# A change to a kernel

A Trainium2 kernel in Tile. Each change is traced through the code before it is run; then its result is given, and at the end why.

## The inputs

From the reference program:

~~~python
D_MODEL = 1024
BATCH = 1
SEQ = 512
DEPTH = 1
DEC_BATCH = 8
DEC_SEQ = 1
PAST_LEN = 4096
PAGE_SIZE = 128
W_A = D_MODEL
N_BLOCKS_A = 8
BLK_A = W_A // N_BLOCKS_A
CONV_A = 4
LRU_C = 8.0
W_B = D_MODEL // 2
CONV_B = 31
W_C = D_MODEL // 2
GS_C = 16
G_C = W_C // GS_C
P_C = 64
N_BRANCH = 3
IN_W = W_A + 2 * W_B + W_C + N_BRANCH * D_MODEL
D_FF = int(math.ceil(8 * D_MODEL / 3 / 256) * 256)
EPS = 1e-6
kernel_name = 'hybrid_rglru_conformer_s5_step'
~~~

## The kernel

This version passes the check below. Parts that the changes do not touch are left out, as marked.

~~~python
import math
from contextlib import ExitStack
import concourse.bass as bass
from concourse import mybir
from concourse.masks import make_identity
from concourse._compat import with_exitstack
F32 = mybir.dt.float32
F32R = mybir.dt.float32r
I32 = mybir.dt.int32
AF = mybir.ActivationFunctionType
ALU = mybir.AluOpType
PSUM = bass.MemoryType.PSUM
DRAM = bass.MemoryType.DRAM
PE = mybir.EngineType.PE
P = 128
NT = 520
HN = 260
EPS = 1e-6
DFF = 2816
ON_POOL = set("""
ac.0 ac.4 ac.6 ac.7 caz.0 caz.1 caz.2 eb.1 ebz.0 ebz.1 ebz.2 ebz.3 hs.0 hs.2 hs.3 hs.4 hs.5 hs.6 hs.7 rho.2
rot.1 rot.2 rot.3 unrot.3 w.glu.0 w.glu.1 w.glu.3 w.in.10 w.in.12 w.in.2 w.in.21 w.in.23 w.in.26 w.in.31 w.in.35
w.in.37 w.in.38 w.in.39 w.in.4 w.in.40 w.in.7 w.in.8 w.w_pa.1 w.w_pa.3 w.w_pa.4 w.w_pa.5 w.w_pa.7 w.w_pb.1
w.w_pb.2 w.w_pb.5 w.w_pb.7 w.w_pc.0 w.w_pc.2 w.w_pc.3 w.w_pc.5 w.w_pc.6 w.w_pc.7 wrg.6 ya.1 ya.2 yg.0 yg.3
""".split())
ON_DVE = set("""
ca.2 ca.3 wt.0 wt.1 wt.3
""".split())
ORDER = """
bs b0.0 cp.0 as b0.1 ct s0 cp.1 ap b1.0 cr.0 b0.2 b1.1 cd.0 cq.1 ci.0 cr.1 b0.3 b1.3 cm.0 cq.0 ci.1 a.0 a.1 a.2
ac.0 cd.1 cp.2 co.0 cq.2 ac.1 cm.1 a.3 cr.2 ag.0 co.1 cd.2 ag.1 ac.2 ar.0 b1.2 ci.2 a.4 a.5 ac.3 cm.2 cp.3 gc.0
gc.1 cr.3 co.2 cd.3 ag.2 cq.3 cm.3 ci.3 ag.3 bc.0 ac.4 ar.1 gc.2 gc.3 ac.5 a.6 co.3 ag.4 ag.5 bc.1 ar.2 a.7 bc.2
gc.4 bc.3 gelu gc.5 ac.6 gc.6 ag.6 glu.0 glu.1 gc.7 ac.7 glu.2 glu.3 ga.0 ag.7 ar.3 asp pc.0 ga.1 pc.1 pc.2 pc.3
pc.4 pc.5 ga.2 ga.3 ga.4 pc.6 pc.7 ga.5 gb.0 lnp pa.0 pa.1 gb.1 pa.2 pa.3 pa.4 ga.6 pa.5 ga.7 pa.6 ln1 gb.2 gb.3
ln2 pa.7 ln3 gb.4 gb.5 pb.0 pb.1 gb.6 gb.7 pb.2 pb.3 pb.4 pb.5 pb.6 pb.7
"""
@with_exitstack
def hybrid_step(ctx: ExitStack, tc, a, o):
    nc = tc.nc
    V, S, G, T, Y = nc.vector, nc.scalar, nc.gpsimd, nc.tensor, nc.sync
    cst = ctx.enter_context(tc.tile_pool(name="cst", bufs=1))
    wp = ctx.enter_context(tc.tile_pool(name="wp", bufs=2))
    qp = ctx.enter_context(tc.tile_pool(name="qp", bufs=11))
    hp = ctx.enter_context(tc.tile_pool(name="hp", bufs=8))
    tp = ctx.enter_context(tc.tile_pool(name="tp", bufs=17))
    dr = ctx.enter_context(tc.tile_pool(name="dr", bufs=1, space=DRAM))
    pmm = ctx.enter_context(tc.tile_pool(name="pmm", bufs=3, space=PSUM))
    pms = ctx.enter_context(tc.tile_pool(name="pms", bufs=2, space=PSUM))
    ctx.enter_context(tc.manual_schedule(engines={PE}))
    def eng(key):
        return G if key in ON_POOL else V
    uid = [0]
    def nm(s):
        uid[0] += 1
        return f"{s}_{uid[0]}"
    def qt(shape, dt=F32):
        return qp.tile(shape, dt, tag="q", name=nm("q"))
    def ht(shape, dt=F32):
        return hp.tile(shape, dt, tag="h", name=nm("h"))
    def tt(shape=(P, NT), dt=F32):
        return tp.tile(list(shape), dt, tag="t", name=nm("t"))
    def mm():
        return pmm.tile([P, 2, 512], F32, tag="mm", name=nm("mm"))
    def ms(shape=(P, 512)):
        return pms.tile(list(shape), F32, tag="ms", name=nm("ms"))
    def hv(t):
        return t.rearrange("p (h n) -> p h n", h=2)
    def pv(t):
        return hv(t)[:, :, 0:256]
    def sv(t):
        return hv(t)[:, :, 256:HN]
    def ev(ps):
        return ps[:, :, 0:HN]
    def evp(ps):
        return ps[:, :, 0:256]
    def evs(ps):
        return ps[:, :, 256:HN]
    def b3(x, n):
        return x.unsqueeze(2).to_broadcast([x.shape[0], x.shape[1], n])
    NOSYNC = mybir.DependencyInfo(mybir.DependencyClass.NoSync, mybir.DependencyReason.DATA)
    last_tab = [None, None]
    def after(ins, name):
        if name is not None:
            tc.add_manual_dep(ins.ins, name, NOSYNC)
        return ins.ins.name
    SETS = {AF.Sqrt: "sqrt_and_others", AF.Sin: "silu_and_others", AF.Silu: "silu_and_others", AF.Exp: "exp_and_others",
            AF.Sigmoid: "sigmoid_and_others", AF.Tanh: "sigmoid_and_others",
            AF.Gelu_apprx_tanh: "gelu_apprx_tanh_and_others"}
    def table(func):
        if SETS[func] != last_tab[1]:
            last_tab[0] = after(S.preload_act_table_set(SETS[func]), last_tab[0])
            last_tab[1] = SETS[func]
    def tact(out, x, func, **kw):
        table(func)
        last_tab[0] = after(S.activation(out, x, func, **kw), last_tab[0])
    ident = cst.tile([P, P], F32, name="ident")
    make_identity(nc, ident)
    eps_t = cst.tile([P, 1], F32, name="eps_t")
    V.memset(eps_t, EPS)
    zero_t = cst.tile([P, 1], F32, name="zero_t")
    V.memset(zero_t, 0.0)
    table(AF.Sqrt)
    vrow = tt([P, 2, P])
    VB = {}
    at = 0
    srow = cst.tile([48, P], F32, name="srow")
    ldt = cst.tile([48, 2], F32, name="ldt")
    def vload(names, eng):
        nonlocal at
        for name in names:
            src = a[name][0]
            src = (src.rearrange("k (t p) -> (k t) p", p=P) if name.startswith("w_conv") else
                   src.rearrange("(t p) -> t p", p=P))
            VB[name] = at
            eng.dma_start(vrow[at:at + src.shape[0], 1, :], src)
            at += src.shape[0]
    xin = [qt([P, 2, 1024]) for _ in range(2)]
    xs_in = ht([8, 1024])
    for t in range(4):
        Y.dma_start(xin[t // 2][:, t % 2, :], a["x_prompt"][0, t * P:(t + 1) * P, :])
        if t == 0:
            vload(("g_mix",), Y)
        elif t == 1:
            Y.dma_start(xs_in, a["x_sample"][:, 0, :])
    G.dma_start(ldt[32:48, :], a["log_dt"][0].rearrange("(s q) -> s q", q=2))
    G.dma_start(srow[0:16, :], a["lam_re"][0].rearrange("(s q) p -> s (q p)", q=2))
    G.dma_start(srow[16:32, :], a["lam_im"][0].rearrange("(s q) p -> s (q p)", q=2))
    braw = tt([P, 2, 16, 16])
    craw = tt([P, 2, 2, P])
    cfm_rows = [tt([120, 512]) for _ in range(2)]
    lru_rows = tt([96, 2, P])
    h_rows = tt([64, P])
    s0_rows = tt([P, 2, P])
    def loads_g():
        seq("g", G.dma_start(vrow[0:124, 0, :], a["w_dw_b"][0].rearrange("k (t p) -> (k t) p", p=P)))
        seq("g", G.dma_start(vrow[124:128, 0, :], a["b_dw_b"][0].rearrange("(t p) -> t p", p=P)))
        for ri, n in enumerate(("b_ssm_re", "b_ssm_im")):
            Y.dma_start(braw[:, ri], a[n][0].rearrange("(s q) p c -> (q p) s c", q=2))
        for ri, n in enumerate(("c_ssm_re", "c_ssm_im")):
            for hf in range(2):
                for q in range(2):
                    Y.dma_start(craw[:, ri, hf, q * 64:(q + 1) * 64],
                                a[n][0].rearrange("(h s q) c p -> h q s c p", h=2, q=2)[hf, q])
        for i in range(2):
            seq("g", G.dma_start(cfm_rows[i], a["state_cfm_conv"][0, 4 * i:4 * i + 4].rearrange("b k c -> (b k) c")))
    def loads_y():
        vload(("b_conv_a", "w_conv_a", "b_rg", "b_ig", "lam_a", "ln_g_b", "ln_b_b", "d_ssm", "b_glu_c", "b_gate",
               "g_ffn"), Y)
        for i in range(2):
            Y.dma_start(lru_rows[:, i, :],
                        a["state_lru_conv"][0, 4 * i:4 * i + 4].rearrange("b k (t p) -> (b k t) p", p=P))
        Y.dma_start(h_rows, a["state_lru_h"][0].rearrange("b (t p) -> (b t) p", p=P))
        for ri, n in enumerate(("state_ssm_re", "state_ssm_im")):
            Y.dma_start(s0_rows[:, ri, :], a[n][0].rearrange("b (s q) p -> (b s) (q p)", q=2))
    def wload(src, c0, nk, ncol, k0=0, nd=1):
        raw = wp.tile([P, nk, ncol], F32, tag="wraw", name=nm("wraw"), bufs=2)
        st = nk // nd
        for d in range(nd):
            Y.dma_start(raw[:, d * st:(d + 1) * st, :],
                        src[(k0 + d * st) * P:(k0 + (d + 1) * st) * P, c0:c0 + ncol].rearrange("(k p) c -> p k c", p=P))
        return raw
    def wsplit(raw, nk, e, dst=None):
        hi, lo = dst or (wp.tile([P, nk, P], F32R, tag="whi", name=nm("whi")),
                         wp.tile([P, nk, P], F32R, tag="wlo", name=nm("wlo")))
        S.activation(hi, raw, AF.Copy)
        e.tensor_tensor(lo, raw, hi.bitcast(F32), op=ALU.subtract)
        return hi, lo
    pend = {}
    def wcol(src, key, c, nk, k0=0, pair=True, dst=None):
        with tc.high_priority():
            e = eng(f"w.{key}.{c}")
            if not pair:
                return wsplit(wload(src, c * P, nk, P, k0), nk, e, dst)
            if (key, c) not in pend:
                raw = wload(src, c * P, nk, 2 * P, k0)
                pend[(key, c)] = raw[:, :, 0:P]
                pend[(key, c + 1)] = raw[:, :, P:2 * P]
            return wsplit(pend.pop((key, c)), nk, e)
    def prod(ps, w, xk, first=True, last=True):
        hi, lo = w
        n = len(xk)
        for k, (xh, xl) in enumerate(xk):
            prod1(ps, hi[:, k, :], lo[:, k, :], xh, xl, first and k == 0, last and k == n - 1)
    def prod1(ps, wh, wl, xh, xl, first, last):
        for i, (w, x) in enumerate(((wh, xh), (wh, xl), (wl, xh))):
            for h in range(2):
                T.matmul(ps[:, h, 0:HN], w, x[:, h * HN:(h + 1) * HN], start=first and i == 0, stop=last and i == 2)
    def split(src, hi, lo, e=V):
        S.activation(hi, src, AF.Copy)
        e.tensor_tensor(lo, src, hi.bitcast(F32), op=ALU.subtract)
    chain = {}
    def seq(key, ins):
        chain[key] = after(ins, chain.get(key))
    def exp_acc(out, x, shape, sl, E=V):
        k, xx, r, p = (cst.tile(shape, F32, name=nm("ex"))[sl] for _ in range(4))
        ki = cst.tile(shape, I32, name=nm("ei"))[sl]
        MG = 12582912.0
# ... lines 198 to 222 left out
    dts = cst.tile([48, 2], F32, name="dts")
    seq("g", exp_acc(dts[row], ldt[row], [48, 2], row, G))
    seq("g", G.tensor_copy(srow[row, :].rearrange("s (q p) -> s q p", q=2), b3(dts[row], 64)))
    ss = cst.tile([P, 6], F32, name="ss")
    V.memset(ss, 1.0)
    junk = {e: ht([P, 1024]) for e in "sv"}
    def sumsq(e, x, dst):
        jk = junk[e][0:x.shape[0], 0:x.shape[1]]
        seq(e, S.activation(jk, x, AF.Square, accum_out=dst) if e == "s" else
            V.scalar_tensor_tensor(jk, x, 1.0, x, op0=ALU.mult, op1=ALU.mult, accum_out=dst))
    vec = cst.tile([P, 2, P], F32, name="vec")
    def vec_t():
        ps = ms((P, 2, P))
        T.transpose(ps[:, 1, 0:at], vrow[0:at, 1, :], ident[0:at, 0:at])
        T.transpose(ps[:, 0, :], vrow[:, 0, :], ident)
        V.tensor_copy(vec[:, 1, 0:at], ps[:, 1, 0:at])
        V.tensor_copy(vec[:, 0, :], ps[:, 0, :])
    def vb(name, i):
        return vec[:, 1, VB[name] + i:VB[name] + i + 1]
    def wdw(k, t):
        return vec[:, 0, k * 4 + t:k * 4 + t + 1]
    xT_d = dr.tile([P, 8, NT], F32, name="xT_d")
    hh = [qt([P, 4, NT], F32R) for _ in range(2)]
    hl = [qt([P, 4, NT], F32R) for _ in range(2)]
    hx = [(hh[k // 4][:, k % 4, :], hl[k // 4][:, k % 4, :]) for k in range(8)]
    w_in = a["w_in"][0]
# ... lines 249 to 251 left out
    uc_w += [tuple(wp.tile([P, 8, P], F32R, tag=tag, name=nm(tag)) for tag in ("whi", "wlo")) for _ in range(2)]
    def uc_hi(c, d):
        sl = slice(4 * d, 4 * d + 4)
        seq("s", S.activation(uc_w[c][0][:, sl], uc_raw[c // 2][:, sl, (c % 2) * P:(c % 2 + 1) * P], AF.Copy))
    def uc_lo(c, d, e="g", n=4, at=0):
        sl = slice(4 * d + at, 4 * d + at + n)
        seq(e, {"g": G, "v": V}[e].tensor_tensor(
            uc_w[c][1][:, sl], uc_raw[c // 2][:, sl, (c % 2) * P:(c % 2 + 1) * P], uc_w[c][0][:, sl].bitcast(F32),
            op=ALU.subtract))
    def halves(x):
        return x.rearrange("p (h n) -> p h n", h=2)
# ... lines 263 to 266 left out
    def x_in(k, t):
        dst = ph4[t // 2][:, k, t % 2 * P:t % 2 * P + P] if k < 4 else psk[k][:, t * P:(t + 1) * P]
        T.transpose(dst, xin[t // 2][:, t % 2, k * P:(k + 1) * P], ident)
    xsT = cst.tile([P, 64], F32, name="xsT")
    hs_t = tt([P, 8, 8])
    xT = [qt([P, 4, NT]) for _ in range(2)]
    gmx = cst.tile([P, 8], F32, name="gmx")
    rstd = cst.tile([P, 5], F32, name="rstd")
    R = tt()
    psr = {}
    hf = {}
    def rstd_of(sl):
        last_tab[0] = chain["s"]
        tact(rstd[:, sl], ss[:, sl], AF.Sqrt, bias=eps_t, scale=1.0 / 1024)
        chain["s"] = last_tab[0]
        seq("v", V.reciprocal(rstd[:, sl], rstd[:, sl]))
    RS = (0, 1, 3, 4)
    def rstd_t(h):
        psr[h] = ms()
        for i in range(2):
            c = RS[2 * h + i]
            T.transpose(psr[h][:, i * P:(i + 1) * P], rstd[:, c:c + 1].to_broadcast([P, P]), ident)
        if h == 0:
            T.transpose(psr[0][:, 256:264], rstd[0:8, 2:3].to_broadcast([8, P]), ident[0:8, 0:8])
    def x_copy4(h, k, e):
        dst, src = xT[0][:, k:k + 2, h * HN:h * HN + 256], ph4[h][:, k:k + 2, :]
        seq(e, S.activation(dst, src, AF.Copy) if e == "s" else V.tensor_copy(dst, src))
    def x_copy(k, e):
        xk = pv(xT[k // 4][:, k % 4, :])
        seq(e, S.activation(xk, halves(psk[k]), AF.Copy) if e == "s" else V.tensor_copy(xk, halves(psk[k])))
    def x_store(i):
        Y.dma_start(xT_d[:, 4 * i:4 * i + 4, :], xT[i])
    def x_h(k, h=None):
        if k not in hf:
            hf[k] = tt()
            rs = halves(psr[0][:, 256:264]) if h == 0 else sv(R)
            seq("v", V.tensor_tensor(sv(hf[k]), halves(hs_t[:, k]), rs, op=ALU.mult))
        if h is None:
            out, x, r = pv(hf[k]), pv(xT[k // 4][:, k % 4, :]), pv(R)
        else:
            sl = slice(h * HN, h * HN + 256)
            out, x, r = hf[k][:, sl], xT[0][:, k, sl], psr[h][:, 0:256]
        seq("v", V.scalar_tensor_tensor(out, x, gmx[:, k:k + 1], r, op0=ALU.mult, op1=ALU.mult))
    def hsl(h):
        return slice(0, NT) if h is None else slice(h * HN, (h + 1) * HN)
    def x_hi(k, h=None):
        seq("s", S.activation(hx[k][0][:, hsl(h)], hf[k][:, hsl(h)], AF.Copy))
    def x_lo(k, h=None):
        sl = hsl(h)
        seq("v", V.tensor_tensor(hx[k][1][:, sl], hf[k][:, sl], hx[k][0][:, sl].bitcast(F32), op=ALU.subtract))
    def r_copy(h):
        seq("v", V.tensor_copy(R[:, h * HN:h * HN + 256], psr[h][:, 0:256]))
        if h == 0:
            seq("v", V.tensor_copy(sv(R), halves(psr[0][:, 256:264])))
# ... lines 321 to 323 left out
    ps = ms((P, 8))
# ... lines 325 to 372 left out
    def uc_step(c, k, hs=(0, 1)):
        for i in range(3):
            for h in hs:
                T.matmul(uc_ps[c][:, h, 0:HN], uc_w[c][i // 2][:, k, :], hx[k][i % 2][:, h * HN:(h + 1) * HN],
                         start=k == 0 and i == 0, stop=k == 7 and i == 2)
    def two(k, hs=(0, 1)):
        uc_step(0, k, hs)
        uc_step(1, k, hs)
    def x_in4(k):
        psk[k] = ms()
        for t in range(4):
            x_in(k, t)
# ... lines 385 to 402 left out
    x_copy(5, "s")
    uc_ps.append(mm())
    x_h(3, 1)
    x_hi(3, 1)
# ... lines 407 to 451 left out
    sc = cst.tile([P, 48], F32, name="sc")
    ps = ms((P, 48))
# ... lines 454 to 465 left out
    def s16(name, n=16):
        sn[name] = cst.tile([P, n], F32, name="s_" + name)
        return sn[name]
    def tmul(out, x, y):
        V.tensor_tensor(out, x, y, op=ALU.mult)
# ... lines 471 to 475 left out
    MG = 12582912.0
    V.tensor_scalar(n_, th, 1.0 / (2 * math.pi), MG, op0=ALU.mult, op1=ALU.add)
    V.tensor_scalar(n_, n_, MG, None, op0=ALU.subtract)
# ... lines 479 to 485 left out
    sin, cos = s16("sin"), s16("cos")
    tact(sin, r_, AF.Sin, bias=zero_t)
    tact(cos, r_, AF.Sin, bias=zero_t, scale=0.5)
    V.scalar_tensor_tensor(cos, cos, -2.0, cos, op0=ALU.mult, op1=ALU.mult)
    V.tensor_scalar(cos, cos, 1.0, None, op0=ALU.add)
    pw = cst.tile([P, 2, 16, 4], F32, name="pw")
    t1, t2, t3, t4 = s16("t1"), s16("t2"), s16("t3"), s16("t4")
    tmul(pw[:, 0, :, 0], mag, cos)
    tmul(pw[:, 1, :, 0], mag, sin)
    ar, ai = pw[:, 0, :, 0], pw[:, 1, :, 0]
    def cmul(o_r, o_i, xr, xi, yr, yi):
        tmul(t1, xr, yr)
        tmul(t2, xi, yi)
        tmul(t3, xr, yi)
        tmul(t4, xi, yr)
        V.tensor_tensor(o_r, t1, t2, op=ALU.subtract)
        V.tensor_tensor(o_i, t3, t4, op=ALU.add)
    cmul(pw[:, 0, :, 1], pw[:, 1, :, 1], ar, ai, ar, ai)
    cmul(pw[:, 0, :, 2], pw[:, 1, :, 2], pw[:, 0, :, 1], pw[:, 1, :, 1], ar, ai)
    cmul(pw[:, 0, :, 3], pw[:, 1, :, 3], pw[:, 0, :, 1], pw[:, 1, :, 1], pw[:, 0, :, 1], pw[:, 1, :, 1])
    den, am1 = s16("den"), s16("am1")
    qq = cst.tile([P, 2, 16], F32, name="qq")
    tmul(t1, lr, lr)
    tmul(t2, li, li)
    V.tensor_tensor(den, t1, t2, op=ALU.add)
    V.reciprocal(den, den)
    V.tensor_scalar(am1, ar, -1.0, None, op0=ALU.add)
    tmul(t1, am1, lr)
    tmul(t2, ai, li)
    V.tensor_tensor(t1, t1, t2, op=ALU.add)
# ... lines 516 to 518 left out
    V.tensor_tensor(t1, t1, t2, op=ALU.subtract)
    tmul(qq[:, 1], t1, den)
    ph = cst.tile([P, 2, 16], F32, name="ph")
# ... lines 522 to 526 left out
    tmul(rho4, rho4, rho4)
    udein = qt([P, 4, 528])
    def evac_uc(ct, ps):
        d = udein[:, ct, 8:520].rearrange("p (j h m) -> p h j m", j=4, h=2)
        for h in range(2):
            src = ps[:, h, 0:256].rearrange("p (m j) -> p j m", j=4)
            if h == 0:
                S.activation(d[:, h], src, AF.Copy)
            else:
                V.tensor_copy(d[:, h], src)
        S.activation(udein[:, ct, 0:8].rearrange("p (h n) -> p h n", h=2), evs(ps), AF.Copy)
        S.activation(udein[:, ct, 520:528].rearrange("p (h n) -> p h n", h=2), evs(ps), AF.Copy)
    for c in range(3):
        evac_uc(c, uc_ps[c])
    ps = mm()
# ... lines 542 to 544 left out
    ud_d = dr.tile([4, P, 528], F32, name="ud_d")
    for ct in range(4):
        Y.dma_start(ud_d[ct], udein[:, ct, :])
    cstf = qt([P, 2048])
    v1 = cstf[:, 0:512].rearrange("p (r s b) -> p r s b", r=2, s=16)
    cT = cstf[:, 512:1024].rearrange("p (r s c) -> p r s c", r=2, s=16)
    cP = cstf[:, 1024:2048].rearrange("p (r s c) -> p r s c", r=2, s=16)
    v2 = cst.tile([P, 2, 16, 8], F32, name="v2")
    tw = [tt([P, 16, 8]) for _ in range(2)]
    def powers(tab, n, br, bi):
        G.memset(tab[:, 0, :, 0:1], 1.0)
        G.memset(tab[:, 1, :, 0:1], 0.0)
        m = 1
        while m < n:
            xr, xi = tab[:, 0, :, 0:m], tab[:, 1, :, 0:m]
            u, w_ = tw[0][:, :, 0:m], tw[1][:, :, 0:m]
            Br, Bi = b3(br, m), b3(bi, m)
            yr, yi = tab[:, 0, :, m:2 * m], tab[:, 1, :, m:2 * m]
            G.tensor_tensor(u, xr, Br, op=ALU.mult)
# ... lines 564 to 568 left out
            m *= 2
            cmul(br, bi, br, bi, br, bi)
    def unit(r, i):
        tmul(t1, r, r)
        tmul(t2, i, i)
        V.tensor_tensor(t1, t1, t2, op=ALU.add)
        V.tensor_scalar(t1, t1, -0.5, 1.5, op0=ALU.mult, op1=ALU.add)
        tmul(r, r, t1)
        tmul(i, i, t1)
# ... lines 578 to 590 left out
        ps = ms((P, 4, P))
# ... lines 592 to 602 left out
    s0 = cst.tile([P, 2, 16, 8], F32, name="s0")
    def load_s0():
        rows = s0_rows
        ps = ms((P, 2, P))
        for ri in range(2):
            T.transpose(ps[:, ri, :], rows[:, ri, :], ident)
            S.activation(s0[:, ri], ps[:, ri, :].rearrange("p (b s) -> p s b", b=8), AF.Copy)
    mask = cst.tile([P, 32], F32, name="mask")
    V.tensor_reduce(mask, ident.rearrange("p (q c) -> p c q", q=4), axis=mybir.AxisListType.X, op=ALU.add)
    snew = cst.tile([P, 2, 8, 16], F32, name="snew")
    pend_s = cst.tile([P, 2, 16], F32, name="pend_s")
    st_c = {}
    def c_pool(ct):
        d = st_c.setdefault(ct, {})
        E = eng(f"eb.{ct}")
# ... lines 618 to 625 left out
        def pwb(ri, k0, k1):
            x = pw[:, ri, s_, k0:k1]
            return x.unsqueeze(3).to_broadcast([P, 4, k1 - k0, 16])
        def kb(x, k):
            return x.unsqueeze(2).to_broadcast([P, 4, k, 16])
        u, w_ = tt([P, 4, 3, 16]), tt([P, 4, 3, 16])
        def halves(dst, k0, x, y, op):
            for q in range(2):
                pr, cc = slice(64 * q, 64 * q + 64), slice(16 * q, 16 * q + 16)
                E.tensor_tensor(dst[pr, :, k0:, cc], x[pr], y[pr], op=op)
# ... lines 636 to 642 left out
        E = V if f"wt.{ct}" in ON_DVE else G
        wt = d["wt"] = ht([P, 2, 4, P])
        wv = wt.rearrange("p r s (c b) -> p r s c b", b=16)
        def f1(ri):
            return v1[:, ri, s_].unsqueeze(2).to_broadcast([P, 4, 8, 16])
        def f2(ri):
            return v2[:, ri, s_].unsqueeze(3).to_broadcast([P, 4, 8, 16])
# ... lines 650 to 658 left out
        E = eng(f"rho.{ct}")
        E.tensor_copy(rho, b3(rho4[:, s_], P))
        E.memset(rho[:, :, 0:1], 0.0)
    def c_pool2(ct):
        d = st_c[ct]
        s_ = slice(4 * ct, 4 * ct + 4)
        E = V if f"ca.{ct}" in ON_DVE else G
# ... lines 666 to 668 left out
        def pwb(ri):
            return pw[:, ri, s_, :].unsqueeze(3).to_broadcast([P, 4, 4, 16])
        def kb(x):
            return x.unsqueeze(2).to_broadcast([P, 4, 4, 16])
        def halves(dst, x, y, op):
            for q in range(2):
                pr, cc = slice(64 * q, 64 * q + 64), slice(16 * q, 16 * q + 16)
                E.tensor_tensor(dst[pr, :, :, cc], x[pr], y[pr], op=op)
# ... lines 677 to 704 left out
    def c_prod(ct):
        d = st_c[ct]
        eb = d["eb"]
        ps = ms((P, P))
        for ri in range(2):
            for q in range(4):
                T.matmul(ps[32 * q:32 * q + 32, :], cP[:, ri, 4 * ct + q, :], eb[:, ri, q, :], start=ri == 0, stop=ri == 1)
        m3 = tt([P, 96 + P])
        G.memset(m3[:, 0:96], 0.0)
        V.scalar_tensor_tensor(m3[:, 96:128], mask, vb("d_ssm", ct), ps[:, 0:32], op0=ALU.mult, op1=ALU.add)
        S.activation(m3[:, 128:96 + P], ps[:, 32:P], AF.Copy)
        d["m3"] = m3
    def c_shift(ct):
        d = st_c[ct]
        m, m3 = d["m"], d["m3"]
        ps = ms((P, 4, P))
        for j in range(4):
            z = 32 * (3 - j)
            T.transpose(ps[:, j, :], m3[:, 96 - z:96 - z + P], ident)
        S.activation(m, ps, AF.Copy)
    def c_in(ct):
# ... lines 726 to 740 left out
        V.tensor_tensor(m1, m1, m2, op=ALU.add)
        E = eng(f"rot.{ct}")
# ... lines 743 to 752 left out
        E = eng(f"unrot.{ct}")
# ... lines 754 to 757 left out
        for ri in range(2):
            G.memset(cs[:, ri, :, 8:9], 0.0)
            G.tensor_copy(cs[:, ri, :, 0:8], s0[:, ri, s_])
            G.tensor_copy(pend_s[:, ri, s_], cs[:, ri, :, 136])
        p1, p2 = tt([P, 4, 8]), tt([P, 4, 8])
        ar_, ai_ = b3(pw[:, 0, s_, 0], 8), b3(pw[:, 1, s_, 0], 8)
        snv = snew[:, :, :, s_].rearrange("p r b s -> p r s b")
        for ri, op in ((0, ALU.subtract), (1, ALU.add)):
            G.tensor_tensor(p1, ar_, s0[:, ri, s_], op=ALU.mult)
            G.tensor_tensor(p2, ai_, s0[:, 1 - ri, s_], op=ALU.mult)
            G.tensor_tensor(p1, p1, p2, op=op)
            G.tensor_tensor(snv[:, ri], p1, e[:, ri, :, P:136], op=ALU.add)
    yg = {}
    marks = {}
    def h_pairs(n):
        res = []
        for _ in range(n):
            yh, yl = ht([P, 2, NT], F32R), ht([P, 2, NT], F32R)
            res += [(yh[:, i, :], yl[:, i, :]) for i in range(2)]
        return res
    def c_out(ct):
        d = st_c[ct]
        ps = mm()
        for j in range(4):
# ... lines 782 to 784 left out
            for i in range(3):
                for q in range(4):
# ... lines 787 to 790 left out
                    T.matmul(ps[32 * q:32 * q + 32, j // 2, col:col + n], lh, rh, start=i == 0, stop=i == 2)
        y = yg[ct] = udein[:, ct, 0:NT]
        yv = pv(y).rearrange("p h (m j) -> p j h m", j=4)
        for b in range(2):
# ... lines 795 to 802 left out
    def c_gelu():
        xk_c.extend(h_pairs(2))
        for k in range(4):
            tact(yg[k], yg[k], AF.Gelu_apprx_tanh, bias=zero_t)
            split(yg[k], *xk_c[k], eng(f"yg.{k}"))
    def c_glu(e_):
        if e_ % 2 == 0:
            ycx.extend(h_pairs(1))
        w = wcol(a["w_glu_c"][0], "glu", e_, 4)
        ps = mm()
        prod(ps, w, xk_c)
        sg = tt()
        tact(hv(sg), ev(ps), AF.Sigmoid, bias=vb("b_glu_c", e_))
        tmul(sg, sg, yg[e_])
        split(sg, *ycx[e_])
    uext = [qt([P, 4, 548]) for _ in range(2)]
    spa = cst.tile([P, 8], F32, name="spa")
    h0 = cst.tile([P, 64], F32, name="h0")
    fin_a = cst.tile([P, 160], F32, name="fin_a")
    def a_states():
        rows, rh = lru_rows, h_rows
        ps = ms((P, 2, 96))
# ... lines 825 to 833 left out
        ps = ms((P, 64))
# ... lines 835 to 837 left out
        z, e_, w1, w2 = (cst.tile([P, 8], F32, name=nm("sp")) for _ in range(4))
        V.tensor_scalar(z, lam, -1.0, None, op0=ALU.mult)
        V.tensor_tensor(z, z, lam, op=ALU.min)
        exp_acc(e_, z, [P, 8], slice(0, P))
        V.tensor_scalar(w1, e_, 2.0, None, op0=ALU.add)
# ... lines 843 to 848 left out
        V.scalar_tensor_tensor(z, z, 1.0, w1, op0=ALU.add, op1=ALU.mult)
        V.tensor_scalar(w1, lam, -1.0, 0.0, op0=ALU.mult, op1=ALU.max)
        V.scalar_tensor_tensor(w1, z, 2.0, w1, op0=ALU.mult, op1=ALU.add)
        V.tensor_scalar(spa, w1, 8.0, None, op0=ALU.mult)
    spn = cst.tile([P, 8], F32, name="spn")
    sph = cst.tile([P, 8], F32, name="sph")
    def a_in(t):
        w = wcol(w_in, "in", t, 8)
        ps = mm()
        prod(ps, w, hx)
        u = uext[t // 4][:, t % 4, :]
        S.activation(u[:, 3:515].rearrange("p (h n) -> p h n", h=2), evp(ps), AF.Copy)
        S.activation(u[:, 515:547].rearrange("p (h b k) -> p h b k", h=2, k=4)[:, :, :, 3], evs(ps), AF.Copy)
    a_st = {}
    def a_conv(t):
        u = uext[t // 4][:, t % 4, :]
        c0 = tp.tile([P, 544], F32, tag="tx", name=nm("tx"), bufs=1)
        S.activation(c0, u[:, 0:544], AF.Identity, bias=vb("b_conv_a", t), scale=vb("w_conv_a", t))
        for k in (1, 2):
            V.scalar_tensor_tensor(c0, u[:, k:k + 544], vb("w_conv_a", 8 * k + t), c0, op0=ALU.mult, op1=ALU.add)
        c = tt()
        V.scalar_tensor_tensor(pv(c), u[:, 3:515].rearrange("p (h n) -> p h n", h=2), vb("w_conv_a", 24 + t),
                               c0[:, 0:512].rearrange("p (h n) -> p h n", h=2), op0=ALU.mult, op1=ALU.add)
        def sm(x):
            return x.rearrange("p (h b k) -> p h b k", h=2, k=4)[:, :, :, 0]
        V.scalar_tensor_tensor(sv(c), u[:, 515:547].rearrange("p (h b k) -> p h b k", h=2, k=4)[:, :, :, 3],
                               vb("w_conv_a", 24 + t),
                               c0[:, 512:544].rearrange("p (h b k) -> p h b k", h=2, k=4)[:, :, :, 3],
                               op0=ALU.mult, op1=ALU.add)
        chh, chl = tt(dt=F32R), tt(dt=F32R)
        split(c, chh, chl, eng(f"ac.{t}"))
        G.tensor_copy(fin_a[:, 0:24].rearrange("p (k t) -> p t k", k=3)[:, t], u[:, 512:515])
        G.tensor_copy(fin_a[:, 24:88].rearrange("p (b t) -> p t b", b=8)[:, t],
# ... lines 882 to 884 left out
    def a_gates(t):
        if t % 2 == 0:
            with tc.high_priority():
                raw, hi, lo = tt([P, 2, 2, P]), tt([P, 2, 2, P], F32R), tt([P, 2, 2, P], F32R)
                for i, n in enumerate(("w_rg", "w_ig")):
                    Y.dma_start(raw[:, i], a[n][0, t:t + 2].rearrange("h i j -> i h j"))
                split(raw, hi, lo, eng(f"wrg.{t}"))
                wrg["w"] = hi, lo
        hi, lo = wrg["w"]
        c, chh, chl = a_st[t]
        res = []
        for i, b in enumerate(("b_rg", "b_ig")):
            ps = mm()
            prod1(ps, hi[:, i, t % 2, :], lo[:, i, t % 2, :], chh, chl, True, True)
            g = tt()
            tact(hv(g), ev(ps), AF.Sigmoid, bias=vb(b, t))
            res.append(g)
        a_st[t] = (c, *res)
    ya = {}
    def a_rec(pair):
        ts_ = (2 * pair, 2 * pair + 1)
        sq = {}
        for t in ts_:
            c, r, ig = a_st[t]
            sq[t] = tt()
            tact(sq[t], r, AF.Tanh, bias=zero_t, scale=sph[:, t:t + 1])
        for t in ts_:
            c, r, ig = a_st[t]
            tact(r, r, AF.Exp, bias=zero_t, scale=spn[:, t:t + 1])
        for t in ts_:
            tact(sq[t], sq[t], AF.Sqrt, bias=zero_t)
        for t in ts_:
            c, aa, ig = a_st[t]
            s = sq[t]
            V.scalar_tensor_tensor(s, aa, 1.0, s, op0=ALU.add, op1=ALU.mult)
            G.tensor_tensor(ig, ig, c, op=ALU.mult)
            tmul(s, s, ig)
            hs = tt([P, 8])
            hsv = hs.rearrange("p (h n) -> p h n", h=2)
            h0v = h0.rearrange("p (h b t) -> p t h b", h=2, t=8)[:, t]
            E = eng(f"hs.{t}")
            E.tensor_tensor(hsv, sv(aa), h0v, op=ALU.mult)
            E.tensor_tensor(hsv, hsv, sv(s), op=ALU.add)
            y = uext[t // 4][:, t % 4, 0:NT]
            V.tensor_tensor_scan(y[:, 0:256], aa[:, 0:256], s[:, 0:256], 0.0, op0=ALU.mult, op1=ALU.add)
            V.tensor_tensor_scan(y[:, HN:HN + 256], aa[:, HN:HN + 256], s[:, HN:HN + 256], y[:, 255:256],
                                 op0=ALU.mult, op1=ALU.add)
            E.tensor_copy(sv(y), hsv)
            G.tensor_copy(fin_a[:, 88 + t:89 + t], y[:, 515:516])
            G.tensor_copy(fin_a[:, 96:160].rearrange("p (b t) -> p t b", b=8)[:, t], hs)
            ya[t] = y
    def a_split():
        res = h_pairs(4)
        for t in range(8):
            split(ya[t], *res[t], eng(f"ya.{t}"))
        return res
    gext = [qt([P, 2, 1096]) for _ in range(2)]
    fin_b = cst.tile([P, 152], F32, name="fin_b")
    def b_states():
        for i in range(2):
            rows = cfm_rows[i]
            ps = ms((P, 4, 120))
            for t in range(4):
                T.transpose(ps[:, t, :], rows[:, t * P:(t + 1) * P], ident[0:120, 0:120])
            for t in range(4):
                dst = gext[t // 2][:, t % 2, 542 + 124 * i:542 + 124 * (i + 1)].rearrange("p (b k) -> p b k", k=31)
                S.activation(dst[:, :, 0:30], ps[:, t, :].rearrange("p (b k) -> p b k", k=30), AF.Copy)
        for x in gext:
            G.memset(x[:, :, 0:30], 0.0)
    def b_in(t):
        w2 = wcol(w_in, "in", 12 + t, 8)
        ps2 = mm()
        prod(ps2, w2, hx)
        sg = tt()
        tact(hv(sg), ev(ps2), AF.Sigmoid, bias=zero_t)
        return sg
    def b_in1(t, sg):
        w1 = wcol(w_in, "in", 8 + t, 8)
        ps1 = mm()
        prod(ps1, w1, hx)
        g = gext[t // 2][:, t % 2, :]
        V.tensor_tensor(g[:, 30:542].rearrange("p (h n) -> p h n", h=2), evp(ps1), pv(sg), op=ALU.mult)
        V.tensor_tensor(g[:, 542:790].rearrange("p (h b k) -> p h b k", h=2, k=31)[:, :, :, 30], evs(ps1), sv(sg), op=ALU.mult)
        G.tensor_copy(fin_b[:, 0:120].rearrange("p (k t) -> p t k", t=4)[:, t], g[:, 512:542])
        G.tensor_copy(fin_b[:, 120:152].rearrange("p (b t) -> p t b", b=8)[:, t],
                      g[:, 542:790].rearrange("p (b k) -> p b k", k=31)[:, :, 30])
    cbt = {}
    b_after = {}
    def b_conv(t):
        g = gext[t // 2][:, t % 2, :]
        acc = cbt[t] = tt() if t == 0 else gext[(t - 1) // 2][:, (t - 1) % 2, 0:NT]
        def win(k):
            return g[:, k:k + 512].rearrange("p (h n) -> p h n", h=2)
        pr = tt([P, 8, 31])
        V.tensor_tensor(pr, g[:, 542:790].rearrange("p (b k) -> p b k", k=31),
                        vec[:, 0, 0:124].rearrange("p (k t) -> p t k", t=4)[:, t].unsqueeze(1).to_broadcast([P, 8, 31]),
                        op=ALU.mult)
        V.tensor_reduce(sv(acc), pr.rearrange("p (h b) k -> p h b k", h=2), axis=mybir.AxisListType.X, op=ALU.add)
        V.tensor_scalar(sv(acc), sv(acc), wdw(31, t), None, op0=ALU.add)
        S.activation(pv(acc), win(0), AF.Identity, bias=wdw(31, t), scale=wdw(0, t))
        for k in range(1, 31):
            ins = V.scalar_tensor_tensor(pv(acc), win(k), wdw(k, t), pv(acc), op0=ALU.mult, op1=ALU.add)
            if k == 1 and t in b_after:
                tc.add_manual_dep(ins.ins, b_after[t], mybir.DependencyInfo(mybir.DependencyClass.NoSync,
                                                                            mybir.DependencyReason.DATA))
        b_after[t + 1] = ins.ins.name
    ones_t = cst.tile([P, P], F32, name="ones_t")
    G.memset(ones_t, 1.0 / 512)
    def colsum(src, ps):
        for h in range(2):
            T.matmul(ps[:, h, 0:HN], ones_t, src[:, h * HN:(h + 1) * HN], start=True, stop=True)
    def sum4(xs):
        s, u = tt(), tt()
        V.tensor_tensor(s, xs[0], xs[1], op=ALU.add)
        G.tensor_tensor(u, xs[2], xs[3], op=ALU.add)
        V.tensor_tensor(s, s, u, op=ALU.add)
        return s
    ln = {}
    def ln_sum():
        ps = ln["mean"] = mm()
        colsum(ln["sum"], ps)
        xs = [cbt[t] for t in range(4)]
        sq = [tt() for _ in range(4)]
        for t in range(4):
            V.tensor_tensor(hv(xs[t]), hv(xs[t]), ev(ps), op=ALU.subtract)
            S.activation(sq[t], xs[t], AF.Square)
        ln["sq"] = sum4(sq)
    def ln_var():
        ps = mm()
        colsum(ln["sq"], ps)
        rs = ln["rs"] = tt()
        tact(hv(rs), ev(ps), AF.Sqrt, bias=eps_t)
        V.reciprocal(rs, rs)
    ybx = []
    def ln_out():
        rs = ln["rs"]
        yh, yl = qt([P, 4, NT], F32R), qt([P, 4, NT], F32R)
        for t in range(4):
            x = cbt[t]
            (V if t % 2 == 0 else G).tensor_tensor(x, x, rs, op=ALU.mult)
            tact(x, x, AF.Silu, bias=vb("ln_b_b", t), scale=vb("ln_g_b", t))
            split(x, yh[:, t, :], yl[:, t, :])
            ybx.append((yh[:, t, :], yl[:, t, :]))
    gt = {}
    def gate(br, c):
        if c % 4 == 0:
            gt[br, c // 4] = qt([P, 4, NT])
        w = wcol(w_in, "in", 20 + 8 * br + c, 8)
        ps = mm()
        prod(ps, w, hx)
        tact(hv(gt[br, c // 4][:, c % 4, :]), ev(ps), AF.Sigmoid, bias=vb("b_gate", 8 * br + c))
    mx = []
    def proj(br, wname, nk, xk, c):
        w = wcol(a[wname][0], wname, c, nk)
        ps = mm()
        prod(ps, w, xk)
        m, g = gt[2, c // 4][:, c % 4, :], gt[br, c // 4][:, c % 4, :]
        V.tensor_tensor(hv(g), ev(ps), hv(g), op=ALU.mult)
        if br != 2:
            V.tensor_tensor(m, m, g, op=ALU.add)
        if br == 1:
            if c % 4 == 0:
                gt["h"], gt["l"] = qt([P, 4, NT], F32R), qt([P, 4, NT], F32R)
            mx.append((gt["h"][:, c % 4, :], gt["l"][:, c % 4, :]))
            split(m, *mx[c])
    yax = []
    def a_pre():
        V.tensor_scalar(spn, spa, -1.0, None, op0=ALU.mult)
        V.tensor_scalar(sph, spa, 0.5, None, op0=ALU.mult)
    def b_low(t):
        if t == 0:
            b_after[0] = marks[3]
        with tc.high_priority(offset=-100000):
            b_conv(t)
    def ln_pre():
        ln["sum"] = sum4([cbt[t] for t in range(4)])
    sgs = {}
    step = {
        "ct": c_tr, "cp": c_pool, "cq": c_pool2, "cr": c_prep, "cd": c_prod, "cm": c_shift, "ci": c_in, "co": c_out,
        "gelu": c_gelu, "glu": c_glu,
        "bs": b_states, "b0": lambda t: sgs.__setitem__(t, b_in(t)), "b1": lambda t: b_in1(t, sgs.pop(t)), "bc": b_low,
        "as": a_states, "ap": a_pre, "s0": load_s0, "a": a_in, "ac": a_conv, "ag": a_gates, "ar": a_rec,
        "asp": lambda: yax.extend(a_split()), "lnp": ln_pre, "ln1": ln_sum, "ln2": ln_var, "ln3": ln_out,
        "gc": lambda c: gate(2, c), "ga": lambda c: gate(0, c), "gb": lambda c: gate(1, c),
        "pc": lambda c: proj(2, "w_pc", 4, ycx, c), "pa": lambda c: proj(0, "w_pa", 8, yax, c),
        "pb": lambda c: proj(1, "w_pb", 4, ybx, c),
    }
    for s_ in ORDER.split():
        f, *i = s_.split(".")
        step[f](*map(int, i))
    x2 = [qt([P, 4, NT]) for _ in range(2)]
    for i in range(2):
        Y.dma_start(x2[i], xT_d[:, 4 * i:4 * i + 4, :])
    fh = [qt([P, 4, NT], F32R) for _ in range(2)]
    fl = [qt([P, 4, NT], F32R) for _ in range(2)]
    V.memset(ones_t, 1.0 / 1024)
    ssum = tt()
    for c in range(8):
        w = wcol(a["w_out"][0], "w_out", c, 8)
        ps = mm()
        prod(ps, w, mx)
        xc = x2[c // 4][:, c % 4, :]
        V.tensor_tensor(hv(xc), ev(ps), hv(xc), op=ALU.add)
        hi, lo = fh[c // 4][:, c % 4, :], fl[c // 4][:, c % 4, :]
        S.activation(hi, xc, AF.Copy, scale=vb("g_ffn", c))
        V.scalar_tensor_tensor(lo, xc, vb("g_ffn", c), hi.bitcast(F32), op0=ALU.mult, op1=ALU.subtract)
        if c == 0:
            S.activation(ssum, xc, AF.Square)
        else:
            sq = tt()
            S.activation(sq, xc, AF.Square)
            G.tensor_tensor(ssum, ssum, sq, op=ALU.add)
    fx = [(fh[k // 4][:, k % 4, :], fl[k // 4][:, k % 4, :]) for k in range(8)]
    R2 = tt()
    w_fi, w_fo = a["w_ffn_in"][0], a["w_ffn_out"][0]
    NF = DFF // P
    def store_states():
        done = []
        def put(src, n, dsts):
            ps = ms((P, P))
            T.transpose(ps[0:n, :], src, ident)
            st = tt([P, P])
            S.activation(st[0:n, :], ps[0:n, :], AF.Copy)
            for r0, r1, dst in dsts:
                last = Y.dma_start(dst, st[r0:r1, :]).ins.name
            if len(done) == 0:
                after(Y.dma_start(o["s_lru_conv"][0, :, 0:2, :], a["state_lru_conv"][0, :, 1:3, :]), last)
                after(Y.dma_start(o["s_cfm_conv"][0, :, 0:29, :], a["state_cfm_conv"][0, :, 1:30, :]), last)
            done.append(last)
        yield put(fin_a[:, 0:88], 88, [
            (0, 24, o["p_lru_conv"][0, 0].rearrange("k (t p) -> (k t) p", p=P)),
            (24, 88, o["s_lru_conv"][0, :, 2, :].rearrange("b (t p) -> b t p", p=P))])
        yield put(fin_a[:, 88:160], 72, [
            (0, 8, o["p_lru_h"][0, 0].rearrange("(t p) -> t p", p=P)),
            (8, 72, o["s_lru_h"][0].rearrange("b (t p) -> (b t) p", p=P))])
        yield put(fin_b[:, 0:120], 120, [(0, 120, o["p_cfm_conv"][0, 0].rearrange("k (t p) -> (k t) p", p=P))])
        yield put(fin_b[:, 120:152], 32, [(0, 32, o["s_cfm_conv"][0, :, 29, :].rearrange("b (t p) -> b t p", p=P))])
        yield put(pend_s.rearrange("p r s -> p (r s)"), 32, [
            (0, 16, o["p_ssm_re"][0, 0].rearrange("(s q) p -> s (q p)", q=2)),
            (16, 32, o["p_ssm_im"][0, 0].rearrange("(s q) p -> s (q p)", q=2))])
        for ri, n in enumerate(("s_ssm_re", "s_ssm_im")):
            yield put(snew[:, ri].rearrange("p b s -> p (b s)"), 128, [(0, 128, o[n][0].rearrange("b (s q) p -> (b s) (q p)", q=2))])
    fin = {}
    def out_t(c, hs=(0, 1)):
        xc = x2[c // 4][:, c % 4, :]
        cs_ = slice(c * P, (c + 1) * P)
        for h in hs:
            last = (c, h) == (7, 1)
            pst = mm().rearrange("p a (b n) -> p (a b) n", n=P) if last else ms((P, 4, P))
            pss = mm().rearrange("p a (b n) -> p (a b) n", n=P) if last else pst
            for i in range(2):
                T.transpose(pst[:, i, :], xc[:, h * HN + i * P:h * HN + (i + 1) * P], ident)
            if last:
                stat(1, 1)
            if h == 1:
                T.transpose(pss[0:8, 2, :], fin["x", c], ident)
            V.tensor_tensor(xo[h][:, :, cs_], pst[:, 0:2], gfin[:, cs_].unsqueeze(1).to_broadcast([P, 2, P]), op=ALU.mult)
            def sample_row():
                return V.tensor_tensor(xso[:, cs_], pss[0:8, 2, :], gfin[0:8, cs_], op=ALU.mult)
            if last:
                fin["row"] = sample_row
            elif h == 1:
                sample_row()
    def squares(c, h=None):
        sl = slice(0, NT) if h is None else slice(h * HN, (h + 1) * HN)
        xc = x2[c // 4][:, c % 4, sl]
        def samples():
            fin["x", c] = tt([P, 8])
            S.activation(fin["x", c].rearrange("p (h n) -> p h n", h=2), sv(x2[c // 4][:, c % 4, :]), AF.Copy)
        if h != 0 and c < 7:
            samples()
        if c == 0:
            fin["sum"] = tt()
            S.activation(fin["sum"][:, sl], xc, AF.Square)
            return
        sq = fin["s"] if (c, h) == (7, 1) else tt()
        S.activation(sq[:, sl], xc, AF.Square)
        if c < 7:
            G.tensor_tensor(fin["sum"][:, sl], fin["sum"][:, sl], sq[:, sl], op=ALU.add)
            return
        fin["s"] = sq
        if h == 1:
            fin["sq", 1] = tt([P, 8])
            S.activation(fin["sq", 1].rearrange("p (h n) -> p h n", h=2), sv(x2[1][:, 3, :]), AF.Square)
            samples()
    rf = cst.tile([P, 5], F32, name="rf")
    one = ones_t[:, 0:1]
    def stat(h, j):
        if j == 0:
            fin["ps"] = mm()
            if h == 1:
                fin["sq", 0] = tt([P, 8])
                G.tensor_copy(fin["sq", 0].rearrange("p (h n) -> p h n", h=2), sv(fin["sum"]))
                fin["pss"] = ms((P, 1))
        x = fin["sum" if j == 0 else "s"]
        for i in range(2):
            T.matmul(fin["ps"][:, i, 0:1], x[:, h * HN + i * P:h * HN + (i + 1) * P], one, start=j == 0, stop=j == 1)
        if h == 1:
            T.matmul(fin["pss"][0:8], fin["sq", j], one, start=j == 0, stop=j == 1)
    def norm_out(h):
        r = rf[:, 2 * h:2 * h + 2]
        rs = rf[0:8, 4:5]
        tact(r, fin["ps"][:, :, 0], AF.Sqrt, bias=eps_t)
        if h == 1:
            tact(rs, fin["pss"][0:8], AF.Sqrt, bias=eps_t[0:8])
        V.reciprocal(r, r)
        for i in range(2):
# ... lines 1192 to 1203 left out
    for half, (f0, f1) in enumerate(((0, 12), (12, 22))):
        act = {}
        for f in range(f0, f1, 2):
            i = (f - f0) // 2
            if i < 4 - half:
                ah, al = ht([P, 2, NT], F32R), ht([P, 2, NT], F32R)
            elif i == 4 - half:
                ah4, al4 = qt([P, 4, NT], F32R), qt([P, 4, NT], F32R)
                ah, al = ah4[:, 0:2, :], al4[:, 0:2, :]
            else:
                ah, al = ah4[:, 2:4, :], al4[:, 2:4, :]
            sils = []
            for j in range(2):
                w = wcol(w_fi, "fi", f + j, 8)
                ps = mm()
                prod(ps, w, fx)
                if half == 0 and f == 0 and j == 0:
                    psq = mm()
                    colsum(ssum, psq)
                    tact(hv(R2), ev(psq), AF.Sqrt, bias=eps_t)
                    V.reciprocal(R2, R2)
                sl = tt()
                V.tensor_tensor(hv(sl), ev(ps), hv(R2), op=ALU.mult)
                tact(sl, sl, AF.Silu, bias=zero_t)
                sils.append(sl)
            for j in range(2):
                w = wcol(w_fi, "fi", NF + f + j, 8)
                ps = mm()
                prod(ps, w, fx)
                if half == 0 and f > 0:
                    next(rows, None)
                up = tt()
                V.tensor_tensor(hv(up), ev(ps), hv(R2), op=ALU.mult)
                tmul(up, up, sils[j])
                split(up, ah[:, j, :], al[:, j, :])
                act[f + j] = (ah[:, j, :], al[:, j, :])
        nk = f1 - f0
        if half == 1:
            gfin = ht([P, 1024])
            Y.dma_start(gfin, a["g_final"].partition_broadcast(P))
            xo = [qt([P, 2, 1024]) for _ in range(2)]
            xso = ht([8, 1024])
        hk = nk // 2
        def fo_add(c, ps, h=None):
            xc = hv(x2[c // 4][:, c % 4, :])
            if h is None:
                V.tensor_tensor(xc, ev(ps), xc, op=ALU.add)
            else:
                V.tensor_tensor(xc[:, h], ps[:, 0, 0:HN], xc[:, h], op=ALU.add)
# ... lines 1253 to 1264 left out
    for h in range(2):
        for c in range(4, 8):
            ps = mm()
            for j in range(2):
                if h == 0:
                    if c == 7:
                        dst = None
                    else:
                        if len(room) < 2:
                            t = qt([P, 3, 5, P], F32R)
                            room += [t[:, i] for i in range(3)]
                        dst = room.pop(0), room.pop(0)
                    wk[c, j] = wcol(w_fo, "fo", c, hk, k0=f0 + j * hk, pair=False, dst=dst)
                hi, lo = wk[c, j]
                for k in range(hk):
                    xh, xl = act[f0 + j * hk + k]
                    for i, (w, x) in enumerate(((hi, xh), (hi, xl), (lo, xh))):
                        T.matmul(ps[:, 0, 0:HN], w[:, k, :], x[:, h * HN:(h + 1) * HN],
                                 start=j == 0 and k == 0 and i == 0, stop=j == 1 and k == hk - 1 and i == 2)
            if (h, c) == (1, 7):
                out_t(6, (1,))
# ... lines 1286 to 1294 left out
            else:
                out_t(7, (0,))
            if h == 1 and c == 6:
                stat(0, 0)
                stat(0, 1)
# ... lines 1300 to 1302 left out
_INS = ["x_prompt", "x_sample", "state_lru_conv", "state_lru_h", "state_cfm_conv", "state_ssm_re", "state_ssm_im",
        "g_mix", "w_in", "w_conv_a", "b_conv_a", "w_rg", "b_rg", "w_ig", "b_ig", "lam_a", "w_dw_b", "b_dw_b",
        "ln_g_b", "ln_b_b", "lam_re", "lam_im", "log_dt", "b_ssm_re", "b_ssm_im", "c_ssm_re", "c_ssm_im", "d_ssm",
        "w_glu_c", "b_glu_c", "b_gate", "w_pa", "w_pb", "w_pc", "w_out", "g_ffn", "w_ffn_in", "w_ffn_out", "g_final"]
_OUTS = [("y_prompt", (1, 512, 1024)), ("y_sample", (8, 1, 1024)), ("p_lru_conv", (1, 1, 3, 1024)),
         ("p_lru_h", (1, 1, 1024)), ("p_cfm_conv", (1, 1, 30, 512)), ("p_ssm_re", (1, 1, 32, 64)),
         ("p_ssm_im", (1, 1, 32, 64)), ("s_lru_conv", (1, 8, 3, 1024)), ("s_lru_h", (1, 8, 1024)),
         ("s_cfm_conv", (1, 8, 30, 512)), ("s_ssm_re", (1, 8, 32, 64)), ("s_ssm_im", (1, 8, 32, 64))]
def kernel(**inputs):
    import numpy as np
    import concourse.bacc as bacc
    import concourse.tile as tile
    from concourse.bass_utils import run_bass_kernel_spmd
    nc = bacc.Bacc("TRN2", target_bir_lowering=False, num_devices=1)
    arrays, args, outs = {}, {}, {}
    for name in _INS:
        arr = np.ascontiguousarray(inputs[name])
        arrays[name] = arr
        args[name] = nc.dram_tensor(name, arr.shape, mybir.dt.from_np(arr.dtype), kind="ExternalInput").ap()
    for name, shape in _OUTS:
        outs[name] = nc.dram_tensor("o_" + name, shape, F32, kind="ExternalOutput").ap()
    with tile.TileContext(nc, schedule_with_timeline_sim=True) as tc:
        hybrid_step(tc, args, outs)
    r = run_bass_kernel_spmd(nc, [arrays], core_ids=[0])
    return tuple(r.results[0]["o_" + name] for name, _ in _OUTS)
~~~

## The check

Each version is built for the chip and then run in the instruction-level simulator with its race detector on. The run must end, and the outputs must be finite and agree with the reference within bounds. A version can fail by a data race, a semaphore race, a deadlock, NaN or inf, wrong values, a read of memory that it has not written, or a refusal by the build. The simulator fills memory that was never written with NaN and refuses most reads of bytes that still belong to an earlier tile. Tile gives a tile its slot at its first write; tiles of one tag take their slots in the order in which the code first writes them, while other ready work may be reordered; a deadlock over slots is found when the kernel is built.

## Change 1, to the kernel above

~~~diff
--- before.py
+++ after.py
@@ -27,12 +27,12 @@
 ca.2 ca.3 wt.0 wt.1 wt.3
 """.split())
 ORDER = """
-bs b0.0 cp.0 as b0.1 ct s0 cp.1 ap b1.0 cr.0 b0.2 b1.1 cd.0 cq.1 ci.0 cr.1 b0.3 b1.3 cm.0 cq.0 ci.1 a.0 a.1 a.2
-ac.0 cd.1 cp.2 co.0 cq.2 ac.1 cm.1 a.3 cr.2 ag.0 co.1 cd.2 ag.1 ac.2 ar.0 b1.2 ci.2 a.4 a.5 ac.3 cm.2 cp.3 gc.0
-gc.1 cr.3 co.2 cd.3 ag.2 cq.3 cm.3 ci.3 ag.3 bc.0 ac.4 ar.1 gc.2 gc.3 ac.5 a.6 co.3 ag.4 ag.5 bc.1 ar.2 a.7 bc.2
-gc.4 bc.3 gelu gc.5 ac.6 gc.6 ag.6 glu.0 glu.1 gc.7 ac.7 glu.2 glu.3 ga.0 ag.7 ar.3 asp pc.0 ga.1 pc.1 pc.2 pc.3
-pc.4 pc.5 ga.2 ga.3 ga.4 pc.6 pc.7 ga.5 gb.0 lnp pa.0 pa.1 gb.1 pa.2 pa.3 pa.4 ga.6 pa.5 ga.7 pa.6 ln1 gb.2 gb.3
-ln2 pa.7 ln3 gb.4 gb.5 pb.0 pb.1 gb.6 gb.7 pb.2 pb.3 pb.4 pb.5 pb.6 pb.7
+bs b0.0 cp.0 as b0.1 gc.0 ct s0 cp.1 ap b1.0 cr.0 b0.2 b1.1 cd.0 cq.1 gc.1 ci.0 cr.1 b0.3 b1.3 cm.0 cq.0 gc.2 ci.1
+a.0 a.1 a.2 ac.0 cd.1 cp.2 co.0 cq.2 ac.1 gc.3 gc.4 cm.1 a.3 cr.2 ag.0 co.1 cd.2 ag.1 ac.2 ar.0 b1.2 ci.2 a.4 a.5
+ac.3 cm.2 cp.3 gc.5 gc.6 gc.7 ga.0 cr.3 co.2 cd.3 ag.2 cq.3 cm.3 ci.3 ag.3 bc.0 ac.4 ar.1 ga.1 ga.2 ac.5 a.6 ga.3
+co.3 a.7 ga.4 ag.4 ag.5 bc.1 ar.2 bc.2 ga.5 bc.3 gelu ga.6 ac.6 ga.7 ag.6 gb.0 glu.0 glu.1 gb.1 ac.7 glu.2 glu.3
+ag.7 ar.3 asp gb.2 pc.0 gb.3 pc.1 pc.2 pc.3 pc.4 pc.5 pc.6 pc.7 gb.4 lnp pa.0 pa.1 pa.2 pa.3 pa.4 pa.5 ln1 gb.5 pa.6
+ln2 gb.6 pa.7 ln3 gb.7 pb.0 pb.1 pb.2 pb.3 pb.4 pb.5 pb.6 pb.7
 """
 @with_exitstack
 def hybrid_step(ctx: ExitStack, tc, a, o):
@@ -1025,27 +1025,35 @@
             tact(x, x, AF.Silu, bias=vb("ln_b_b", t), scale=vb("ln_g_b", t))
             split(x, yh[:, t, :], yl[:, t, :])
             ybx.append((yh[:, t, :], yl[:, t, :]))
+    g_d = dr.tile([3, 8, P, NT], F32, name="g_d")
     gt = {}
     def gate(br, c):
-        if c % 4 == 0:
-            gt[br, c // 4] = qt([P, 4, NT])
         w = wcol(w_in, "in", 20 + 8 * br + c, 8)
         ps = mm()
         prod(ps, w, hx)
-        tact(hv(gt[br, c // 4][:, c % 4, :]), ev(ps), AF.Sigmoid, bias=vb("b_gate", 8 * br + c))
-    mx = []
+        g = tt()
+        tact(hv(g), ev(ps), AF.Sigmoid, bias=vb("b_gate", 8 * br + c))
+        Y.dma_start(g_d[br, c], g)
+    mx, mg = [], {}
+    ahead = [(br, c) for br in (2, 0, 1) for c in range(8)]
     def proj(br, wname, nk, xk, c):
+        while ahead and len(gt) < 3:
+            n = ahead.pop(0)
+            gt[n] = tt()
+            Y.dma_start(gt[n], g_d[n[0], n[1]])
+        if br == 2 and c % 4 == 0:
+            mg[c // 4] = qt([P, 4, NT])
         w = wcol(a[wname][0], wname, c, nk)
         ps = mm()
         prod(ps, w, xk)
-        m, g = gt[2, c // 4][:, c % 4, :], gt[br, c // 4][:, c % 4, :]
-        V.tensor_tensor(hv(g), ev(ps), hv(g), op=ALU.mult)
+        m, g = mg[c // 4][:, c % 4, :], gt.pop((br, c))
+        V.tensor_tensor(hv(m if br == 2 else g), ev(ps), hv(g), op=ALU.mult)
         if br != 2:
             V.tensor_tensor(m, m, g, op=ALU.add)
         if br == 1:
             if c % 4 == 0:
-                gt["h"], gt["l"] = qt([P, 4, NT], F32R), qt([P, 4, NT], F32R)
-            mx.append((gt["h"][:, c % 4, :], gt["l"][:, c % 4, :]))
+                mg["h"], mg["l"] = qt([P, 4, NT], F32R), qt([P, 4, NT], F32R)
+            mx.append((mg["h"][:, c % 4, :], mg["l"][:, c % 4, :]))
             split(m, *mx[c])
     yax = []
     def a_pre():
~~~

### Trace

1. The diff, hunk by hunk.
 - ORDER: gates `gc`, `ga`, `gb` move earlier and are spread among other steps; `a.7` moves ahead of `ag.4`. This moves the `wcol` calls, so it touches tags `wraw`, `whi`, `wlo`, `mm`.
 - `gate`: the q tile is dropped; the result goes to `g = tt()` (tag t, 17 slots) and then by `Y.dma_start(g_d[br, c], g)` to a new DRAM tile `[3, 8, P, NT]`.
 - `proj`: `gt` becomes a prefetch dictionary of at most 3 t tiles filled from `g_d`; the accumulators become `mg[0]`, `mg[1]` (q tag); `mg["h"]`, `mg["l"]` replace the old entries.

2. Is every step still present exactly once? Gates: gc.0; gc.1; gc.2; gc.3 gc.4; gc.5 gc.6 gc.7; ga.0; ga.1 ga.2; ga.3; ga.4; ga.5; ga.6; ga.7; gb.0 to gb.7 singly. That is 24. a.0-a.7, ac.0-ac.7, ag.0-ag.7, pc, pa and pb each appear eight times. `ci.3 ag.3 bc.0` keeps its order, so whatever sets `marks[3]` before bc.0 still comes first. The list is complete.

3. Is `g_d[br, c]` written before it is read? pc.0 loads (2,0),(2,1),(2,2); each later `proj` pops one and loads one, so call n loads entry n+2. pc.6 loads (0,0), after ga.0. pa.6 loads (1,0) and pa.7 loads (1,1), after gb.0 and gb.1. pb.0 loads (1,2), and pb.5 loads (1,7); gb.7 stands before pb.0. Every read follows its write in the code, on the same DRAM tile, as with `xT_d`, so Tile's dependency orders the read after the store's completion semaphore. The Trainium skill's DMA page demands exactly that wait between two DMAs on one queue.

4. Operands in `proj`: `V.tensor_tensor(hv(m if br == 2 else g), ev(ps), hv(g), ...)` has one PSUM input and one SBUF input, fp32 all through, which is legal by the skill's PSUM page (at most one PSUM tensor). `m` is first written at br == 2 and then accumulated for br 0 and 1. `gt.pop((br, c))` always finds its key, since the prefetch order equals the call order pc, pa, pb.

5. Is `vb("b_gate", ...)` available at gc.0? gc.0 comes after `as`. `a_states` uses `lam`, whose parameter is loaded only through `vload` into `vrow`, the same batch as `b_gate`. The line that defines `lam` is left out, so the exact call of `vec_t` is not shown; nothing printed points to a later one.

6. q slots (11). Around pc.4: hh and hl 4, uext up to 2, gext 2, mg 2, so 10 at most. The old code held up to six gate tiles in this tag; the new one holds two. Closed.

7. t slots (17). A gate adds one tile that dies after its store; the prefetch adds three in the p phase. At gc.3, after ac.1, the printed holders are six tiles of `a_st[0]`, `a_st[1]`, plus `sgs[2]` and m3; ag.0 a little later adds raw, hi, lo, so it already demands more. At ln1: cbt[0], the sum, four squares, two of `sum4` and three prefetched tiles, about 11. Hidden tiles in the c steps prevent an exact total, but no printed count reaches 17.

8. `wcol` with moved gates. It loads two columns at once: `raw = wload(src, c * P, nk, 2 * P, k0)`, keeps both views in `pend`, and the second column is read only when its own step calls `pend.pop`. The tile is `tag="wraw", bufs=2`. A pair therefore keeps its slot until the `wsplit` of its second column. How many pairs are open at once?
 Old order: b0.0 opens (12,13); b0.1 closes it; b1.0 opens (8,9); b0.2 opens (14,15), two open; b1.1 closes (8,9); b0.3 closes (14,15). Later: gc.6 open with glu.0, two; ga.0 with pc.0, two; ga.4 with pc.6, two; gb.0 with pa.0, two; pa.4 with ga.6, two; pa.6 with gb.2, two. The old order never opens a third.
 (b1.3 finds no key (in,11) and loads 11 and 12; the unused view has no reader and holds nothing. b1.2 later loads 10 and 11 the same way.)

9. New order, by hand:
 - b0.0: opens (12,13). Open 1.
 - b0.1: reads 13, closes. Open 0.
 - gc.0: column 20+16+0 = 36, opens (36,37). Open 1.
 - b1.0: column 8, opens (8,9). Open 2.
 - b0.2: column 14, needs a third `wraw` tile for (14,15).
 - b1.1: reads column 9, would close (8,9).
 - gc.1: reads column 37, would close (36,37); it stands after cd.0 and cq.1.
 At b0.2 both slots are held: one by (36,37) until gc.1, the other by (8,9) until b1.1.

10. Can b1.1 run ahead of b0.2 to free a slot? Its reads of column 9 are in `wsplit`: `S.activation(hi, raw, AF.Copy)` and the subtract, which write fresh tiles of tags `whi` and `wlo` with the pool's `bufs=2`. Tiles of one tag are first written in code order, so b1.1's `whi` follows b0.2's `whi`. The first write of b0.2's `whi` reads the (14,15) raw tile, which has no slot. gc.1's `whi` comes later still. `high_priority` in `wcol` changes priority, not this order.
 The ring: (14,15) load waits for release of (8,9) or (36,37); that release waits for the `wsplit` of b1.1 or gc.1; that waits for b0.2's `whi`; that waits for the (14,15) load. PE, held in code order by `manual_schedule(engines={PE})`, adds the same order on the products.

11. Could either slot free otherwise? The release of a tile depends on all of its accessors, and column 37 of the gc.0 tile is read by gc.1's `wsplit`, column 9 by b1.1's. Neither accessor is optional. Nor does another tag help: `wload` always uses `wraw` with `bufs=2`.

12. Further places of the same kind, briefly: gc.2 opens (38,39) while a.0/a.1 open and close one more, then a.2 opens (2,3), which makes two; gc.3 closes (38,39). Around ga.3 with a.6 open the count stays within two. The first place that breaks is b0.2, and it suffices.

13. Weighing: the DRAM round trip, prefetch order, operand legality and q slots hold; the t count shows no overflow. The moved gc.0 leaves a half-used pair open across b1.0 and b0.2, so three pairs contend for two `wraw` slots in a closed ring that no schedule escapes. The forecast is a deadlock over slots, found when the kernel is built, before any value is computed.

Verdict before the run: it deadlocks (chance of passing: 4 in 100).

### Result

The version deadlocked.

~~~text
DeadlockException: Deadlock detected!
Tile wraw_135_1234 (needed by I-1235, InstDMACopy from kernel.py::159) is waiting for a slot of tag 'wraw' of pool 'wp' (bufs=2); all of that tag's slots are held by wraw_109_1045, wraw_127_1154.
If the tiles on a line above must be live at the same time, raise bufs= for their tag or give some of them another tag.
  line 1332, in kernel: with tile.TileContext(nc, schedule_with_timeline_sim=True) as tc:
~~~

## Trying a fix

Steps 9 and 10 found this. The waiting `wraw_135_1234` matches pair (14,15) of `b0.2`; holders `wraw_109_1045` and `wraw_127_1154` match (36,37) of `gc.0` and (8,9) of `b1.0`. Placing `gc.1` before `b0.2` closes (36,37) in time.

~~~diff
--- before.py
+++ after.py
@@ -28,5 +28,5 @@
 """.split())
 ORDER = """
-bs b0.0 cp.0 as b0.1 gc.0 ct s0 cp.1 ap b1.0 cr.0 b0.2 b1.1 cd.0 cq.1 gc.1 ci.0 cr.1 b0.3 b1.3 cm.0 cq.0 gc.2 ci.1
+bs b0.0 cp.0 as b0.1 gc.0 ct s0 cp.1 ap b1.0 cr.0 gc.1 b0.2 b1.1 cd.0 cq.1 ci.0 cr.1 b0.3 b1.3 cm.0 cq.0 gc.2 ci.1
 a.0 a.1 a.2 ac.0 cd.1 cp.2 co.0 cq.2 ac.1 gc.3 gc.4 cm.1 a.3 cr.2 ag.0 co.1 cd.2 ag.1 ac.2 ar.0 b1.2 ci.2 a.4 a.5
 ac.3 cm.2 cp.3 gc.5 gc.6 gc.7 ga.0 cr.3 co.2 cd.3 ag.2 cq.3 cm.3 ci.3 ag.3 bc.0 ac.4 ar.1 ga.1 ga.2 ac.5 a.6 ga.3
~~~

With `gc.1` first, `b0.2` finds only (8,9) open. Recounting the rest of ORDER, `gc.2` with `a.2`, `gc.4` with `a.4`, `ga.2` with `a.6`, `gb.0` with `glu.0`, `gb.2` with `pc.0`, `gb.4` with the `pa` pairs and `gb.6` with `pa.6` never exceed two. The moved gate's t tile dies after its store, where `b0.2` asks for one anyway. Left-out c-step tiles remain the main risk, a small one. Chance of passing: 88 in 100.

The patched version passed the check.

The run confirms that `gc.1` before `b0.2` removes the deadlock and that no fault was hidden behind it for the check; the patched version was not run on a chip. The patch cures the fault: one step moves, and the DRAM store and the prefetch stay. It gives up a little of the spread, as `gc.1` no longer stands between `cq.1` and `ci.0`. No second printed place opens a third pair.

## Why change 1 failed

The rule comes from the code and the message: a pair keeps its `wraw` slot until the `wsplit` of its second column, and `bufs=2` allows two such pairs. A step that opens a third must come after the second column of one of them. In the kernel before the change, gc.0 stood after both b1.1 and b0.3, so at most two pairs were open.

On a chip. The build stops while the instructions are being ordered, so no program exists and nothing reaches a chip.

The trace in hindsight. The forecast was right. Steps 8 to 10 decided it: the life of a pair, the three pairs that meet at b0.2, and the order of `whi` that closes the ring.

Step 6 is false in "held up to six gate tiles": the old ORDER has at most five live, because gb.4 comes after pa.3 and pa.7, the last readers of both ga tiles. The verdict did not use it.

Step 5 rested on left-out lines (`lam`, the call of `vec_t`), and step 7 could not total the t tiles because of hidden ones. The patched version keeps gc.0 at its early place, the DRAM gates and the prefetch, and it passes, so those doubts are settled for its order.

To carry over. When steps are reordered in a kernel whose loads serve two steps from one tile, count the half-used tiles open at each step against `bufs`. The second user must not stand behind a load that needs a slot beyond that number where a kept order ties the two, as here the first writes of `whi` put the `wsplit` of the second column behind the `wsplit` that reads that load.
